# A change to a kernel

A Trainium2 kernel in raw Bass. Each change is traced through the code before it is run; then its result is given, and at the end why.

## The inputs

From the reference program:

~~~python
D_MODEL = 2048
BATCH = 1
SEQ = 256
DEPTH = 1
HEAD_DIM = 128
A_Q_HEADS = 8
A_KV_HEADS = 2
A_GROUP = A_Q_HEADS // A_KV_HEADS
WINDOW = 128
A_BLOCK = 128
B_HEADS = 8
GRID_W = 64
WIN_H = 8
WIN_W = 16
Q_COL_BLOCK = 16
K_COL_SPAN = Q_COL_BLOCK + WIN_W
D_FF = 5632
CONV_W = 3
ROPE_THETA = 10000.0
EPS = 1e-6
NEG = -1e30
A_Q_DIM = A_Q_HEADS * HEAD_DIM
A_KV_DIM = A_KV_HEADS * HEAD_DIM
B_DIM = B_HEADS * HEAD_DIM
IN_SPLITS = [A_Q_DIM, A_KV_DIM, A_KV_DIM, B_DIM, B_DIM, B_DIM, D_MODEL, D_MODEL]
IN_COLS = sum(IN_SPLITS)
NSA_HEADS = 8
NSA_KV_GROUPS = 2
NSA_HG = NSA_HEADS // NSA_KV_GROUPS
NSA_DK = 128
NSA_WIDTH = NSA_HEADS * NSA_DK
KV_W = NSA_KV_GROUPS * NSA_DK
CMP_BLOCK = 32
CMP_STRIDE = 16
SEL_BLOCK = 64
SEL_TOPN = 16
WINDOW_2 = 512
Q_BLOCK = 128
FORCE = 1e4
NEG_2 = -1e30
RET_HEADS = 4
RET_DK = 256
RET_DV = 256
RET_WIDTH = RET_HEADS * RET_DV
RET_CHUNK = 128
ROPE_BASE = 10000.0
GN_EPS = 1e-6
MIX_WIDTH = NSA_WIDTH + RET_WIDTH
T5_BUCKETS = 32
def setup_inputs(seed=0):
    out = dict(first_inputs(seed))
    for name, value in second_inputs(seed + 1).items():
        if name != "x":
            out[name + "_2"] = value
    return out
def setup_inputs(seed=0):
    import zlib
    import numpy as np
    out = dict(_drawn_inputs(seed))
    spreads = {}
    factors = {'norm_mix': 7.425,
     'a_q_norm': 8.0,
     'a_k_norm': 8.0,
     'a_sink': 8.0,
     'b_q_norm': 8.0,
     'b_k_norm': 8.0,
     'b_rpb': 3.307,
     'conv_b': 40.488,
     'cmp_pe_k_2': 64.0,
     'cmp_b1_k_2': 200.0,
     'cmp_b1_v_2': 200.0,
     'norm_ffn': 8.0,
     'norm_mix_pre_2': 4.097,
     'cmp_w1_k_2': 4.323,
     'cmp_w2_k_2': 4.268,
     'cmp_pe_v_2': 38.485,
     't5_bias_2': 7.441,
     'norm_mix_post_2': 51.546,
     'norm_mlp_pre_2': 39.886,
     'norm_mlp_post_2': 53.074}
    for name, (base, spread) in spreads.items():
        noise = np.random.default_rng([zlib.crc32(name.encode()), seed]).standard_normal(out[name].shape)
        drawn = base * np.exp(spread * noise) if base else spread * noise
        out[name] = __import__('jax').numpy.asarray(drawn.astype(out[name].dtype))
    for name, factor in factors.items():
        out[name] = (out[name] * factor).astype(out[name].dtype)
    return out
~~~

## The kernel

This version passes the check below. Parts that the changes do not touch are left out, as marked.

~~~python
import math
import numpy as np
import concourse.bass as bass
from concourse import mybir
F32 = mybir.dt.float32
F32R = mybir.dt.float32r
ACT = mybir.ActivationFunctionType
ALU = mybir.AluOpType
AX = mybir.AxisListType
P = 128
SEQ = 256
NT = SEQ // P
D = 2048
KC = D // P
DFF1 = 5632
DFF2 = 8192
EPS = 1e-6
# ... lines 18 to 20 left out
COLS = 512
RAW_SLOTS = 4
SPLIT_SLOTS = 4
AHEAD = 3
# ... lines 25 to 28 left out
RET_BLOCKS = 8
N_GATES = 24
RET_HEADS, RET_D = 4, 256
NCMP, CMP_BLOCK, CMP_STRIDE = 15, 32, 16
UP1_PASSES = [(0, 4), (4, 4), (8, 3)]
UP2_PASSES = 4
# ... lines 35 to 48 left out
S_RET = S_IN2 + 8 * IN2_BLOCKS
S_OUT2 = S_RET + 8 * RET_BLOCKS
S_UP2, S_DOWN2 = [], []
# ... lines 52 to 56 left out
N_STEPS = _s
# ... lines 58 to 63 left out
R_RET = R_IN2 + IN2_BLOCKS
R_OUT2 = R_RET + RET_BLOCKS
R_DOWN2 = [R_OUT2 + 4 + 4 * i for i in range(UP2_PASSES)]
# ... lines 67 to 71 left out
C_UP2 = [22 + 4 * i for i in range(UP2_PASSES)]
T_MERGE, T_FFN1, T_MIX2, T_RETO, T_MLP2 = 0, 8, 16, 24, 28
Q_GAIN = {"mix1": 0, "ffn1": 16, "mix2": 32, "mlp2": 48}
Q_BQ, Q_BK = 64, 65
Q_CONVW = 66
Q_CONVB = Q_CONVW + 3 * 88
Q_B1K = Q_CONVB + 88
Q_B1V = Q_B1K + 1
Q_PEK = Q_B1V + 1
Q_PEV = Q_PEK + CMP_BLOCK
# ... lines 82 to 87 stand in the diff
    def __init__(self, eng, sem):
        self.eng, self.sem, self.n, self.past = eng, sem, 0, 0
# ... lines 90 to 94 left out
    def link(self, ins):
        self.n += 1
        ins.then_inc(self.sem, 1)
        self.eng.wait_ge(self.sem, self.past + self.n)
def shape_constants():
# ... lines 100 to 104 left out
    def tiles(m):
# ... lines 106 to 148 left out
def build(nc, a, out, scratch, scratch_cols, scratch_scales):
# ... lines 150 to 154 left out
    x_rows = at("x_rows", [P, NT, D], 0)
    ot = at("ot", [P, KC, SEQ], 0)
    raw = [at(f"raw{i}", [P, 4, COLS], 16 + 8 * i) for i in range(RAW_SLOTS)]
    wh = [at(f"wh{i}", [P, 2, COLS], 48 + 4 * i, F32R) for i in range(SPLIT_SLOTS)]
    wl = [at(f"wl{i}", [P, 2, COLS], 64 + 4 * i, F32R) for i in range(SPLIT_SLOTS)]
    ha = at("ha", [P, KC, 2, SEQ], 80, F32R)
    hb = at("hb", [P, KC, 2, SEQ], 112, F32R)
# ... lines 162 to 179 left out
    rows = at("rows", [P, NT, D], 148)
# ... lines 181 to 185 left out
    y_rows = rows
    gain_row = at("gain_row", [P, D], 184)
# ... lines 188 to 228 left out
    ident = at("ident", [P, P], small)
    par = at("par", [P, Q_COLS], small + 0.5)
    sums = at("sums", [P, 16], small + 2.5)
    rstd = at("rstd", [P, 16], small + 2.5625)
    neghalf = at("neghalf", [P, 32], small + 2.625)
# ... lines 234 to 245 left out
    squares = at("squares", [P, COLS], 218)
    part = at("part", [P, 6, NT, 4], small + 3.625)
# ... lines 248 to 250 left out
    last_gained = at("last_gained", [P, NT, COLS], 16)
    unused = at("unused", [P, 4], small + 3.5625)
    rsb = at("rsb", [P, 2, 4], small + 3.5)
    psum = nc.alloc_psum_tensor("psum", [P, 8, COLS], F32)
# ... lines 255 to 273 stand in the diff
    bias_in = [nc.alloc_semaphore(f"bias_in{i}") for i in range(2)]
    t5_bias_in = [nc.alloc_semaphore(f"t5_bias_in{i}") for i in range(2)]
# ... lines 276 to 279 left out
    (hi_done, lo_done, mm_done, row_free, chan_free) = (
        sem[n] for n in ("hi_done", "lo_done", "mm_done", "row_free", "chan_free"))
# ... lines 282 to 293 left out
    QK_BANK, SC_BANK, PT_BANK, O_BANK = 4, 5, 6, 7
    def row_bank(g):
        for first in R_DOWN1[:2] + R_DOWN2:
            if first <= g < first + 4:
                return 2 * (g - first)
        return 6 if g == R_OUT1 + 3 else 2 * (g % 2)
    def fill_bank(F):
        return 4 + F % 2 if F in (T_FFN1 + 6, T_FFN1 + 7) else 4 + F % 4
# ... lines 302 to 308 left out
    def _(sp):
# ... lines 310 to 352 left out
        for u in range(4, 12):
            b, j = u // 4, u % 4
            weight_load(u, 0, w_in[:, 4 * j:4 * j + 4, b * COLS:(b + 1) * COLS])
            if b == 1:
                cols = slice(j * COLS, (j + 1) * COLS)
                sp.dma_start(x_rows[:, :, cols], x_view[:, :, cols]).then_inc(x_rows_in[j], 16)
            elif j == 0:
                sp.dma_start(ident[:], a["ident"]).then_inc(sem["ident_in"], 16)
# ... lines 361 to 388 left out
                weight_load(S_BRANCH // 2 + j, i, w[:, 4 * (j % 2):4 * (j % 2) + 4, bass.ds(i * COLS, COLS)])
# ... lines 390 to 397 stand in the diff
            sp.wait_ge(sem["scales_out"], 32 * (use + 1))
            sp.dma_start(rstd_row[:], bass.AP(scratch_scales.tensor, SEQ * use, [[0, P], [1, SEQ]])
                         ).then_inc(sem["rstd_row_ok"], 16)
        wu = view("w_up")
        for (j0, n), su, sd in zip(UP1_PASSES, S_UP1, S_DOWN1):
            peeled = 0
            if j0 == 0:
# ... lines 405 to 411 stand in the diff
                    col = (j // 4) * DFF1 + (j0 + peeled) * COLS
                    u = su // 2 + j
                    sp.wait_ge(lo_done, 2 * (u - RAW_SLOTS) + 2 + 16 * i)
                    sp.dma_start(raw[u % RAW_SLOTS][:], wu[:, 4 * (j % 4):4 * (j % 4) + 4,
                                                           bass.ds(i * COLS + col, COLS)]
# ... lines 417 to 447 left out
                sp.wait_ge(sem["t5_rows_ok"], 1)
                sp.dma_start(scratch, t5_rows[:]).then_inc(sem["t5_st"], 16)
                sp.wait_ge(sem["t5_cols_ok"], 1)
                sp.dma_start(scratch_cols.rearrange("(c p) h -> p c h", p=P), t5_cols[:]).then_inc(sem["t5_st"], 16)
            if u == 12:
                sp.wait_ge(sem["t5_st"], 32)
                sp.dma_start(cmp_dist[:], bass.AP(scratch_cols.tensor, 8, [[8, P], [128, 23], [1, 8]])
                             ).then_inc(sem["cmp_dist_in"], 16)
# ... lines 456 to 460 left out
        def t5_bias(h):
# ... lines 462 to 464 left out
                sp.wait_ge(sem["t5_mm"], 2)
            for t in range(NT):
                src = bass.AP(scratch.tensor, 512 * h + P * t + 1, [[1, P], [1, SEQ]])
# ... lines 468 to 479 left out
        for j in range(4):
            weight_load(S_OUT2 // 2 + j, 0, w_out2[:, 4 * j:4 * j + 4, 0:COLS])
        sp.wait_ge(sem["at_osb"], outs_before(NH))
        sp.dma_start(gain_row[:], bass.AP(a["norm_mix_post_2"].tensor, 0, [[0, P], [1, D]])
                     ).then_inc(sem["grow_in"], 16)
        column_blocks(S_OUT2 + 8, "w_out_2", 0, 4, COLS, 3)
# ... lines 486 to 492 stand in the diff
            if p == UP2_PASSES - 1:
                sp.wait_ge(sem["gained"], 4)
                sp.wait_ge(row_free, FREE + R_OUT2 + 4)
                sp.dma_start(gain_row[:], bass.AP(a["norm_mlp_post_2"].tensor, 0, [[0, P], [1, D]])
# ... lines 497 to 510 stand in the diff
        pool.memset(neghalf[:], -0.5).then_inc(sem["consts_set"], 1)
        for i in range(FREE):
            pool.memset(unused[:, i:i + 1], 0.0).then_inc(row_free, 1)
            pool.memset(unused[:, 2 + i:3 + i], 0.0).then_inc(chan_free, 1)
        pool.wait_ge(sem["consts_set"], 1)
        def inverse_root(dst, src, scale, n, done):
            chain.link(pool.tensor_scalar(dst, src, scale, EPS, ALU.mult, ALU.add))
            pool.tensor_tensor(dst, dst, neghalf[:, 0:n], ALU.pow).then_inc(done, 1)
        def norm(n):
            pool.wait_ge(sem["norm_ss"], 8 * n + 8)
# ... lines 521 to 532 stand in the diff
        pool.wait_ge(sem["near_in"], 16)
        def masked_bias(h):
            pool.wait_ge(bias_in[h % 2], 64 * (h // 2 + 1))
            pool.tensor_tensor(bias[h % 2][:], bias[h % 2][:], near[:], ALU.add).then_inc(sem["bias_ok"], 1)
# ... lines 537 to 544 left out
        for p in range(2):
            pool.memset(u_pad[p][:, :, 0:1], 0.0).then_inc(sem["cmask_in"], 1)
            pool.memset(u_pad[p][:, :, SEQ + 1:SEQ + 2], 0.0).then_inc(sem["cmask_in"], 1)
        norm(2)
# ... lines 549 to 557 stand in the diff
        def ahead(step, i=0, m=0):
            q = step + AHEAD
            if q < 8 and q % 2 == 0:
                act.wait_ge(raw_first[q // 2], 16)
            else:
                act.wait_ge(raw_in[q // 2 % RAW_SLOTS], 16 * (q // 8 + 1) + 16 * m * i)
            if q >= SPLIT_SLOTS:
                act.wait_ge(mm_done, q - SPLIT_SLOTS + 1 + 8 * m * i)
            act.activation(wh[q % SPLIT_SLOTS][:], raw[q // 2 % RAW_SLOTS][:, 2 * (q % 2):2 * (q % 2) + 2, :],
                           ACT.Copy).then_inc(hi_done, 1)
        def row_blocks(step0, g0, n, per, evac, extra=None):
            if per != 8 or extra:
                for b in range(n):
                    for j in range(per):
                        ahead(step0 + per * b + j)
                        if extra:
                            extra(b, j)
                    evac(b, g0 + b, step0 + per * (b + 1), 0, 0)
                return
            if n % 2:
                for j in range(8):
                    ahead(step0 + j)
                evac(0, g0, step0 + 8, 0, 0)
            with act.Fori(0, n // 2) as i:
                for b in (n % 2, n % 2 + 1):
                    for j in range(8):
                        ahead(step0 + 8 * b + j, i, 2)
                    evac(b, g0 + b, step0 + 8 * (b + 1), i, 2)
        def copy_rows(dst, n, b0=0):
            def evac(b, g, end, i, m):
                act.wait_ge(mm_done, end + 8 * m * i)
                for t in range(NT):
                    ins = act.activation(dst[:, b + b0 + m * i, t, :], psum[:, 2 * (g % 2) + t, :], ACT.Copy,
                                         scale=rstd[:, 2 * n + t:2 * n + t + 1])
# ... lines 592 to 598 left out
                    act.wait_ge(sem["norm_ss"], 8 * n + 2 * c + t)
                act.activation(squares[:], src[:, t, c * COLS:(c + 1) * COLS], ACT.Square,
                               accum_out=part[:, n, t, c:c + 1]).then_inc(sem["norm_ss"], 1)
        def fill_hi(dst, fill0, f, gain):
            F = fill0 + f
            act.wait_ge(sem["tr_full"], F + 1)
            for k in (2 * f, 2 * f + 1):
                ins = act.activation(dst[:, k, 0, :], psum[:, fill_bank(F), SEQ * (k % 2):SEQ * (k % 2) + SEQ],
                                     ACT.Copy, scale=par[:, Q_GAIN[gain] + k:Q_GAIN[gain] + k + 1])
            ins.then_inc(sem["tr_hi"], 1)
# ... lines 609 to 670 left out
        act.wait_ge(sem["consts_set"], 1)
        act.activation(squares[:, 0:32], neghalf[:], ACT.Copy).then_inc(sem["act_warm"], 1)
        act.wait_ge(sem["act_warm"], 1)
# ... lines 674 to 691 left out
                act.wait_ge(sem["norm_rs"], 1)
# ... lines 693 to 700 left out
                           ).then_inc(sem["ot_hi"], 1)
# ... lines 702 to 710 left out
        def merged_hi(n):
            for f in range(2):
                F = T_MERGE + 2 * n + f
                act.wait_ge(sem["tr_full"], F + 1)
                act.activation(hb[:, 2 * (F - T_MERGE):2 * (F - T_MERGE) + 2, 0, :],
                               psum[:, 4 + F % 4, :].rearrange("p (a b) -> p a b", a=2), ACT.Copy
                               ).then_inc(sem["tr_hi"], 1)
# ... lines 718 to 730 left out
                    ins.then_inc(sem["sig_done"], 1)
# ... lines 732 to 736 left out
        row_blocks(S_OUT1, R_OUT1, 4, 8, no_evac, extra=out1_hook)
        def up1_stage(p, j, v, pair, i):
            if j == 0:
                act.wait_ge(sem["cmask_in"], 4)
# ... lines 741 to 790 left out
        def pair(bank, n=2 * SEQ, rows=P):
# ... lines 792 to 802 left out
                act.wait_ge(sem["t5_mm"], 2)
                act.activation(t5_cols[:].rearrange("p c h -> p (c h)"), psum[:, 6, 0:32], ACT.Copy
                               ).then_inc(sem["t5_cols_ok"], 1)
# ... lines 806 to 816 left out
                               ).then_inc(sem["hid_copied"], 1)
# ... lines 818 to 824 left out
                act.wait_ge(sem["hid_tr"], 1)
# ... lines 826 to 845 left out
                act.wait_ge(sem["kall_mm"], 1)
                act.wait_ge(sem["t5_st"], 32)
                act.activation(k_all[:, 0:2, :], pair(4), ACT.Copy).then_inc(sem["kall_ok"], 1)
# ... lines 849 to 855 left out
                    act.wait_ge(sem["norm_rs"], 3)
# ... lines 857 to 861 left out
                act.wait_ge(sem["kall_mm"], 2)
                act.activation(k_all[:, 2:4, :], pair(4), ACT.Copy).then_inc(sem["kall_ok"], 1)
# ... lines 864 to 881 left out
                               ).then_inc(sem["ot_hi"], 1)
            if s % 8 == 7:
                copy_rows(ret, 2)(s // 8, R_RET + s // 8, S_RET + s + 1, 0, 0)
        def mix_stage(b, j):
            if b:
                if j == 4:
                    sum_squares(3, rows, b - 1)
                return
            if j == 0:
                act.wait_ge(row_free, FREE + R_RET + RET_BLOCKS)
                act.activation(ret[:, 7, :, :], ret[:, 7, :, :], ACT.Silu).then_inc(sem["silu_g"], 1)
            if j in (1, 4):
                for f in range(2 * (j == 4), 2 * (j == 4) + 2):
                    F = T_RETO + f
# ... lines 896 to 914 stand in the diff
                act.activation(u_sum[:], psum[:, 4 * (c % 2):4 * (c % 2) + 4, 0:SEQ], ACT.Copy
                               ).then_inc(sem["usum_done"], 1)
            if j == 3:
                act.wait_ge(sem["act_ready"], 11 + c + 1 + 4 * i)
                act.activation(ha[:, 4 * (c % 4):4 * (c % 4) + 4, 0, :], u_act[:], ACT.Copy).then_inc(sem["hb_hi"], 1)
# ... lines 920 to 930 stand in the diff
                    if 1 <= b < 5:
                        up2_stage(j, 4 * p + b - 1, i)
# ... lines 933 to 949 stand in the diff
    @block.vector
    def _(dve):
        chain = Chain(dve, sem["dve_chain"])
        def ahead(step, i=0, m=0):
            q = step + AHEAD
            dve.wait_ge(hi_done, q + 1 + 8 * m * i)
            dve.tensor_tensor(wl[q % SPLIT_SLOTS][:], raw[q // 2 % RAW_SLOTS][:, 2 * (q % 2):2 * (q % 2) + 2, :],
                              wh[q % SPLIT_SLOTS][:].bitcast(F32), ALU.subtract).then_inc(lo_done, 1)
        def row_blocks(step0, g0, n, per, evac, extra=None):
            if per != 8 or extra or n == 4:
                for b in range(n):
                    for j in range(per):
                        ahead(step0 + per * b + j)
                        if extra:
                            extra(b, j)
                    evac(b, g0 + b, step0 + per * (b + 1), 0, 0)
                return
            if n % 2:
                for j in range(8):
                    ahead(step0 + j)
                evac(0, g0, step0 + 8, 0, 0)
            with dve.Fori(0, n // 2) as i:
                for b in (n % 2, n % 2 + 1):
                    for j in range(8):
                        ahead(step0 + 8 * b + j, i, 2)
                    evac(b, g0 + b, step0 + 8 * (b + 1), i, 2)
        def no_evac(b, g, end, i, m):
            pass
        def fill_lo(dst, fill0, f, gain):
            F = fill0 + f
            dve.wait_ge(sem["tr_hi"], F + 1)
            for k in (2 * f, 2 * f + 1):
                col = Q_GAIN[gain] + k
                ins = dve.scalar_tensor_tensor(
                    dst[:, k, 1, :], psum[:, fill_bank(F), SEQ * (k % 2):SEQ * (k % 2) + SEQ], par[:, col:col + 1],
                    dst[:, k, 0, :].bitcast(F32), ALU.mult, ALU.subtract)
            ins.then_inc(sem["tr_lo"], 1)
# ... lines 987 to 990 left out
            dve.wait_ge(sem["tr_hi"], F + 1)
            dve.tensor_tensor(dst[:, :, 1, :], psum[:, 4 + F % 4, :].rearrange("p (a b) -> p a b", a=2),
                              dst[:, :, 0, :].bitcast(F32), ALU.subtract).then_inc(sem["tr_lo"], 1)
# ... lines 994 to 1114 left out
            dve.wait_ge(sem["ot_hi"], c + 1)
            dve.tensor_tensor(ha[:, 2 * c:2 * c + 2, 1, :], ot[:, 2 * c:2 * c + 2, :],
                              ha[:, 2 * c:2 * c + 2, 0, :].bitcast(F32), ALU.subtract).then_inc(sem["ot_lo"], 1)
# ... lines 1118 to 1145 left out
            dve.wait_ge(sem["sig_done"], n + 1)
            if n >= 2:
                dve.wait_ge(sem["tr_full"], T_MERGE + 2 * n - 2)
# ... lines 1149 to 1160 left out
                              ).then_inc(sem["merge_rows"], 1)
        def add_rows(dst, add=True):
# ... lines 1163 to 1177 left out
        row_blocks(S_OUT1, R_OUT1, 4, 8, add_rows(x_rows), extra=enter_ffn1)
# ... lines 1179 to 1252 left out
                dve.wait_ge(sem["t5_in"], 80)
                dve.wait_ge(sem["t5_mm"], 1)
                dve.tensor_tensor(t5_rows[:], psum[0:8, 7, :], t5_ahead[:], ALU.add).then_inc(sem["t5_rows_ok"], 1)
# ... lines 1256 to 1270 left out
                dve.wait_ge(sem["cmp_dist_in"], 16)
# ... lines 1272 to 1328 left out
        for s in range(8 * RET_BLOCKS):
# ... lines 1330 to 1356 left out
            if 58 <= s < 62:
                c = s - 58
                dve.wait_ge(sem["ot_hi"], 8 + c + 1)
                dve.tensor_tensor(ha[:, 2 * c:2 * c + 2, 1, :], mix_t[:, 2 * c:2 * c + 2, :],
                                  ha[:, 2 * c:2 * c + 2, 0, :].bitcast(F32), ALU.subtract).then_inc(sem["ot_lo"], 1)
        def gain_rows(n, c, loads):
            dve.wait_ge(sem["norm_ss"], 8 * n + 2 * c + 2)
            dve.wait_ge(sem["grow_in"], 16 * loads)
            cols = slice(c * COLS, (c + 1) * COLS)
# ... lines 1366 to 1387 stand in the diff
                normalised(3)
            if j == 1:
                gated(2)
                gated(3)
# ... lines 1392 to 1416 stand in the diff
                dve.tensor_tensor(u_sum[:], psum[:, 4 * (c % 2):4 * (c % 2) + 4, SEQ:2 * SEQ], u_sum[:], ALU.add
                                  ).then_inc(chan_free, 1)
            if j == 1:
                dve.wait_ge(chan_free, FREE + C_UP2[0] + c + 1 + 4 * i)
# ... lines 1421 to 1427 left out
            if j == 4:
                dve.wait_ge(sem["hb_hi"], 11 + c + 1 + 4 * i)
                h = ha[:, 4 * (c % 4):4 * (c % 4) + 4, :, :]
                dve.tensor_tensor(h[:, :, 1, :], u_act[:], h[:, :, 0, :].bitcast(F32), ALU.subtract
                                  ).then_inc(sem["hb_lo"], 1)
# ... lines 1433 to 1460 stand in the diff
        ff2_pass(0)
# ... lines 1462 to 1484 stand in the diff
            if q == 0:
                pe.wait_ge(sem["lo_first"], 1)
            else:
                pe.wait_ge(lo_done, q + 1 + 8 * m * i)
            s = q % SPLIT_SLOTS
            for c in range(2):
                if q == 0 and c == 1:
                    pe.wait_ge(lo_done, 1)
                for t in range(NT):
                    acc = psum[:, row_bank(g) + t, :]
                    hi = src[:, chunks[c], 0, t * P:(t + 1) * P]
                    lo = src[:, chunks[c], 1, t * P:(t + 1) * P]
                    pe.matmul(acc, hi, wh[s][:, c, :], start=first and c == 0, stop=False)
# ... lines 1498 to 1503 stand in the diff
                for j in range(per):
                    if ready:
                        ready(j)
                    rows_step(q0 + j, i, m, src, (2 * j, 2 * j + 1), g, j == 0, j == per - 1)
                    if extra:
                        extra(b, j)
            if per != 8 or extra or n == 4:
                for b in range(n):
                    one(b, g0 + b, step0 + per * b, 0, 0)
                return
            if n % 2:
                one(0, g0, step0, 0, 0)
            with pe.Fori(0, n // 2) as i:
                for b in (n % 2, n % 2 + 1):
                    one(b, g0 + b, step0 + 8 * b, i, 2)
        def channel_step(q, i, m, v, j, src):
# ... lines 1520 to 1544 left out
                pe.wait_ge(sem["tr_lo"], F - 1 if F in (T_FFN1 + 6, T_FFN1 + 7) else F - 3)
# ... lines 1546 to 1548 left out
            ins.then_inc(sem["tr_full"], 1)
# ... lines 1550 to 1561 left out
            return lambda j: pe.wait_ge(sem["tr_lo"], fill0 + j + 1)
# ... lines 1563 to 1594 left out
                    pe.wait_ge(sem["kall_ok"], 1 if kind == "slc" else 2)
# ... lines 1596 to 1640 left out
                        pe.wait_ge(sem["ot_lo"], 4 * br + j + 1)
# ... lines 1642 to 1647 left out
                    pe.wait_ge(sem["merge_rows"], n)
# ... lines 1649 to 1654 left out
                pe.wait_ge(sem["merge_rows"], 4)
# ... lines 1656 to 1658 left out
                pe.wait_ge(sem["tr_lo"], T_FFN1 + 4)
            enter_ffn1(b, j)
        row_blocks(S_OUT1, R_OUT1, 4, 8, hb, split_by(T_MERGE), extra=out1_hook)
# ... lines 1662 to 1670 left out
        def first_pair(step0, c0, src, fill0, rows_early, rows_before, extra):
            pe.wait_ge(row_free, FREE + rows_early)
            pe.wait_ge(chan_free, FREE + c0 - 1)
            for j in range(8):
                pe.wait_ge(sem["tr_lo"], fill0 + j + 1)
                channel_step(step0 + j, 0, 0, 0, j, src)
                extra(j)
            pe.wait_ge(row_free, FREE + rows_before)
            pe.wait_ge(chan_free, FREE + c0)
            for j in range(8):
                channel_step(step0 + 8 + j, 0, 0, 1, j, src)
        def hb_by(base, per_count):
            return lambda j: pe.wait_ge(sem["hb_lo"], base + (2 * j + 1) // 4 + 1)
# ... lines 1684 to 1716 left out
        def four_transposes(bank, src, rows=P):
# ... lines 1718 to 1727 left out
                pe.wait_ge(sem["tr_lo"], T_MIX2 + j + 1)
# ... lines 1729 to 1735 left out
                pe.wait_ge(sem["t5_in"], 80)
                pe.matmul(psum[0:8, 7, :], t5_tab[:], t5_up[:], start=True, stop=True).then_inc(sem["t5_mm"], 1)
# ... lines 1738 to 1740 left out
                ins.then_inc(sem["t5_mm"], 1)
# ... lines 1742 to 1748 left out
                pe.wait_ge(sem["t5_rows_ok"], 1)
# ... lines 1750 to 1770 left out
                pe.wait_ge(sem["t5_cols_ok"], 1)
# ... lines 1772 to 1776 left out
                pe.wait_ge(sem["hid_copied"], 2)
# ... lines 1778 to 1780 left out
                ins.then_inc(sem["hid_tr"], 1)
# ... lines 1782 to 1810 left out
                four_transposes(4, lambda c, t: proj2[:, 3, t, c * HD:(c + 1) * HD]).then_inc(sem["kall_mm"], 1)
# ... lines 1812 to 1816 left out
                        pe.wait_ge(sem["kall_ok"], 1)
# ... lines 1818 to 1867 left out
                four_transposes(4, lambda c, t: proj2[:, 4, t, c * HD:(c + 1) * HD]).then_inc(sem["kall_mm"], 1)
# ... lines 1869 to 1873 left out
        def ret_fills(f0):
            pe.wait_ge(sem["ro_ok"], RET_HEADS if f0 else 1)
            pe.wait_ge(sem["ro_gated"], f0 + 2)
            for f in (f0, f0 + 1):
                transposes(T_RETO + f, lambda c, t: ret_o[:, t, (2 * f + c) * P:(2 * f + c + 1) * P])
        def mix_ready(j):
            if j < 4:
                pe.wait_ge(sem["ot_lo"], 8 + j + 1)
# ... lines 1882 to 1899 stand in the diff
            channel_blocks(S_UP2[p] + 16 * peeled, C_UP2[p] + 2 * peeled, 2 - peeled, hb, rows_before)
            pe.wait_ge(chan_free, FREE + C_UP2[p] + 3)
            for b in range(4):
                g = R_DOWN2[p] + b
# ... lines 1904 to 1912 stand in the diff
DRAM_INPUTS = ["x", "w_in", "a_q_norm", "a_k_norm", "a_sink", "b_rpb", "w_branch_a", "w_branch_b", "w_out", "w_up",
               "w_down", "w_in_2", "cmp_w1_k_2", "cmp_w2_k_2", "cmp_w1_v_2", "cmp_w2_v_2", "t5_bias_2", "w_out_2",
               "norm_mix_post_2", "w_up_2", "w_down_2", "norm_mlp_post_2"]
def kernel(**inputs):
# ... lines 1917 to 1927 left out
    scratch = nc.dram_tensor("distance_rows", (8, 512), F32, kind="Internal").ap()
# ... lines 1929 to 1933 left out
~~~

## The check

Each version is built for the chip and then run in the instruction-level simulator with its race detector on. The run must end, and the outputs must be finite and agree with the reference within bounds. A version can fail by a data race, a semaphore race, a deadlock, NaN or inf, wrong values, a read of memory that it has not written, or a refusal by the build. The simulator fills memory that was never written with NaN and refuses most reads of bytes that still belong to an earlier tile.

## Change 1, to the kernel above

~~~diff
--- before.py
+++ after.py
@@ -82,6 +82,7 @@
 Q_COLS = Q_PEV + CMP_BLOCK
 SLOT = 3
 RET_START = SLOT * 17
+FIRST_FILLS = 3
 FREE = 2
 KB = 1024
 class Chain:
@@ -255,19 +256,18 @@
     names = """
       par_in par_rest warm_set raw_k0 xt_hi xt_lo ident_in hi_first lo_first cos1_in sin1_in again_in band_in near_in sink_in xre_in
       hi_done lo_done mm_done row_free chan_free
-      act_chain dve_chain pool_chain pe_chain consts_set act_warm
+      act_chain dve_chain pool_chain consts_set act_warm
       norm_ss norm_rs tr_full tr_hi tr_lo scales_out rstd_row_ok gained
       an_ss an_rs a_ready bn_ss bn_rs bn_ok
       bias_ok at_qk at_qksb at_sc at_s at_nm at_p at_pn at_pt at_ptsb at_o at_osb
-      sig_done merge_rows ot_hi ot_lo x_ready
+      sig_done merge_rows ot_hi ot_lo
       half_ok u_scaled tap_done conv_mid conv_done silu_done act_ready hb_hi hb_lo usum_done
-      row_done
       wg_in wg_hi wg_lo gate_mm gate_half gate_sum gate_tr gate_ok
-      t5_in t5_mm t5_rows_ok t5_cols_ok t5_st cmp_dist_in cb_ok hid_copied hid_tr kall_mm kall_ok
+      t5_in t5_mm t5_rows_ok t5_cols_ok t5_st cmp_dist_in hid_copied hid_tr kall_mm kall_ok
       kvt_mm kvt_ok qall_mm qall_ok cin_ok w2_in hid_mm hid_ok kv_mm kv_ok
       cs_mm cs_ok cs_exp cs_p cpt_mm cpt_ok
       rtab_in rope_ok silu_g rq_mm rq_ok rk_mm rk_ok rs_mm rp_ok ro_mm ro_stat ro_rs ro_ok ro_gated
-      post_ok last_gained y_first var_ok grow_in out_in y_rows_ok cmask_in sync_bank
+      first_tile post_first tile0_full tile0_hi tile0_lo post_ok last_gained y_last var_ok grow_in out_in cmask_in
     """.split()
     sem = {n: nc.alloc_semaphore(n) for n in names}
     raw_in = [nc.alloc_semaphore(f"raw_in{i}") for i in range(RAW_SLOTS)]
@@ -390,8 +390,8 @@
         sp.wait_ge(sem["ot_lo"], 8)
         sp.dma_start(x_rows[:], x_view).then_inc(sem["xre_in"], 16)
         column_blocks(S_OUT1, "w_out", 0, 4, 0, 4)
-        def scale_row(n, use):
-            sp.wait_ge(sem["norm_rs"], n + 1)
+        def scale_row(n, use, roots):
+            sp.wait_ge(sem["norm_rs"], roots)
             for t in range(NT):
                 to = bass.AP(scratch_scales.tensor, SEQ * use + P * t, [[1, P], [1, 1]])
                 sp.dma_start(to, rstd[:, 2 * n + t:2 * n + t + 1]).then_inc(sem["scales_out"], 16)
@@ -405,7 +405,7 @@
                 for j in range(8):
                     weight_load(su // 2 + j, 0, wu[:, 4 * (j % 4):4 * (j % 4) + 4,
                                                    j // 4 * DFF1:j // 4 * DFF1 + COLS])
-                scale_row(1, 0)
+                scale_row(1, 0, 2)
                 su, peeled = su + 16, 1
             with sp.Fori(0, n - peeled) as i:
                 for j in range(8):
@@ -486,7 +486,7 @@
         for p in range(UP2_PASSES):
             if p == 0:
                 column_blocks(S_UP2[0], "w_up_2", 0, 4, 0, 2)
-                scale_row(4, 1)
+                scale_row(4, 1, 6)
                 column_blocks(S_UP2[0] + 16, "w_up_2", 0, 4, 2 * COLS, 2)
             else:
                 column_blocks(S_UP2[p], "w_up_2", 0, 4, 4 * p * COLS, 4)
@@ -497,14 +497,15 @@
                              ).then_inc(sem["grow_in"], 16)
             column_blocks(S_DOWN2[p], "w_down_2", 16 * p, 4, 0, 4)
         o = out.rearrange("o (t p) n -> p (o t) n", p=P)
-        for c in range(3):
-            sp.wait_ge(sem["post_ok"], 8 + c + 1)
+        sp.wait_ge(sem["post_ok"], 8 + 3)
+        sp.dma_start(o[:, 0, 0:3 * COLS], x_rows[:, 0, 0:3 * COLS]).then_inc(sem["out_in"], 16)
+        sp.wait_ge(sem["post_ok"], 8 + 4)
+        sp.dma_start(o[:, 0, 3 * COLS:], x_rows[:, 0, 3 * COLS:]).then_inc(sem["out_in"], 16)
+        for c in range(4):
             cols = slice(c * COLS, (c + 1) * COLS)
-            sp.dma_start(o[:, :, cols], x_rows[:, :, cols]).then_inc(sem["out_in"], 16)
-        for t in range(NT):
-            sp.wait_ge(sem["post_ok"], 11 + t + 1)
-            sp.dma_start(o[:, t, 3 * COLS:], x_rows[:, t, 3 * COLS:]).then_inc(sem["out_in"], 16)
-        sp.wait_ge(sem["out_in"], 16 * 5)
+            sp.wait_ge(sem["post_ok"], 12 + c + 1)
+            sp.dma_start(o[:, 1, cols], x_rows[:, 1, cols]).then_inc(sem["out_in"], 16)
+        sp.wait_ge(sem["out_in"], 16 * 6)
     @block.gpsimd
     def _(pool):
         chain = Chain(pool, sem["pool_chain"])
@@ -521,12 +522,12 @@
             chain.link(pool.tensor_tensor(pairs[:], part[:, n, :, 0:2], part[:, n, :, 2:4], ALU.add))
             chain.link(pool.tensor_tensor(sums[:, 2 * n:2 * n + 2], pairs[:, :, 0], pairs[:, :, 1], ALU.add))
             inverse_root(rstd[:, 2 * n:2 * n + 2], sums[:, 2 * n:2 * n + 2], 1.0 / D, 2, sem["norm_rs"])
-        def late_root(n, count):
-            pool.wait_ge(sem["norm_ss"], 8 * n + 6)
-            pool.tensor_tensor(unused[:, 0:2], neghalf[:, 0:2], neghalf[:, 0:2], ALU.mult)
+        def late_root(n, count, tiles):
+            pool.wait_ge(sem["norm_ss"], 8 * n + 6 + tiles[0])
+            chain.link(pool.tensor_tensor(unused[:, 0:2], neghalf[:, 0:2], neghalf[:, 0:2], ALU.mult))
             pool.wait_ge(sem["var_ok"], count)
-            r = rstd[:, 2 * n:2 * n + 2]
-            pool.tensor_tensor(r, r, neghalf[:, 0:2], ALU.pow).then_inc(sem["norm_rs"], 1)
+            r = rstd[:, 2 * n + tiles[0]:2 * n + tiles[-1] + 1]
+            pool.tensor_tensor(r, r, neghalf[:, 0:len(tiles)], ALU.pow).then_inc(sem["norm_rs"], 1)
         norm(0)
         pool.wait_ge(sem["an_ss"], 1)
         inverse_root(rsq[:, 0:24], ssq[:, 0:24], 1.0 / HD, 24, sem["an_rs"])
@@ -549,9 +550,11 @@
         for r in range(RET_HEADS):
             pool.wait_ge(sem["ro_stat"], r + 1)
             inverse_root(grs[:, r % 2, :], bag[:, r % 2, :, 1], 1.0, 2, sem["ro_rs"])
-        late_root(3, 1)
+        for t in range(NT):
+            late_root(3, 1 + t, (t,))
         norm(4)
-        late_root(5, 2)
+        for t in range(NT):
+            late_root(5, 3 + t, (t,))
     @block.scalar
     def _(act):
         chain = Chain(act, sem["act_chain"])
@@ -896,19 +899,41 @@
                     act.wait_ge(sem["tr_full"], F + 1)
                     act.activation(ha[:, 8 + 2 * f:10 + 2 * f, 0, :], pair(4 + F % 4), ACT.Copy
                                    ).then_inc(sem["tr_hi"], 1)
-        def mix_rows(b, g, end, i, m):
-            act.wait_ge(mm_done, end)
-            if b == 3:
-                for t in range(NT):
-                    act.wait_ge(sem["norm_ss"], 8 * 3 + 6 + t)
-                    if t:
-                        act.wait_ge(sem["gained"], 4)
-                    act.activation(squares[:], psum[:, 2 * (g % 2) + t, :], ACT.Square,
-                                   accum_out=part[:, 3, t, 3:4]).then_inc(sem["norm_ss"], 1)
-                return
-            act.activation(rows[:, :, b * COLS:(b + 1) * COLS], psum[:, 2 * (g % 2):2 * (g % 2) + 2, :],
-                           ACT.Copy).then_inc(row_free, 1)
-        row_blocks(S_OUT2, R_OUT2, 4, 8, mix_rows, extra=mix_stage)
+        def mix_rows(b):
+            act.wait_ge(mm_done, S_OUT2 + 8 * (b + 1))
+            bank = row_bank(R_OUT2 + b)
+            act.activation(rows[:, :, b * COLS:(b + 1) * COLS], psum[:, bank:bank + 2, :], ACT.Copy
+                           ).then_inc(row_free, 1)
+        def mix_square(t):
+            act.wait_ge(sem["norm_ss"], 8 * 3 + 6 + t)
+            act.activation(squares[:], psum[:, row_bank(R_OUT2 + 3) + t, :], ACT.Square,
+                           accum_out=part[:, 3, t, 3:4]).then_inc(sem["norm_ss"], 1)
+        def tile_hi(f, t):
+            act.wait_ge(*((sem["tr_full"], T_MLP2 + f + 1) if t else (sem["tile0_full"], f + 1)))
+            for k in (2 * f, 2 * f + 1):
+                col = SEQ * (k % 2) + P * t
+                ins = act.activation(hb[:, k, 0, P * t:P * t + P], psum[:, fill_bank(T_MLP2 + f), col:col + P],
+                                     ACT.Copy, scale=par[:, Q_GAIN["mlp2"] + k:Q_GAIN["mlp2"] + k + 1])
+            ins.then_inc(sem["tr_hi" if t else "tile0_hi"], 1)
+        for b in range(4):
+            for j in range(8 if b < 3 else 5):
+                ahead(S_OUT2 + 8 * b + j)
+                mix_stage(b, j)
+            if b < 3:
+                mix_rows(b)
+        act.wait_ge(sem["first_tile"], 1)
+        mix_square(0)
+        ahead(S_OUT2 + 29)
+        tile_hi(0, 0)
+        ahead(S_OUT2 + 30)
+        tile_hi(1, 0)
+        tile_hi(2, 0)
+        ahead(S_OUT2 + 31)
+        act.wait_ge(mm_done, S_OUT2 + 32)
+        mix_square(1)
+        ahead(S_UP2[0])
+        for f in range(FIRST_FILLS):
+            tile_hi(f, 1)
         def up2_stage(j, c, i):
             if j == 0:
                 act.wait_ge(mm_done, S_UP2[0] + 8 * (c % 4 + 1) + 64 * (c // 4) + 64 * i)
@@ -920,11 +945,11 @@
         def ff2_pass(p, i=0):
             for b in range(8):
                 for j in range(8):
-                    if S_UP2[p] + 8 * b + j + AHEAD < N_STEPS:
+                    if S_UP2[p] + 8 * b + j + AHEAD < N_STEPS and (p, b, j) != (0, 0, 0):
                         ahead(S_UP2[p] + 8 * b + j, i, 8)
                     if p == 0 and b == 0:
-                        if j < 6:
-                            fill_hi(hb, T_MLP2, 2 + j, "mlp2")
+                        if j < 5:
+                            fill_hi(hb, T_MLP2, FIRST_FILLS + j, "mlp2")
                         if 2 <= j < 6:
                             act.wait_ge(sem["post_ok"], 2 * (j - 2) + 2)
                             sum_squares(4, x_rows, j - 2)
@@ -933,17 +958,12 @@
                     if p == UP2_PASSES - 1 and b > 4 and j == 4:
                         act.wait_ge(row_free, FREE + R_DOWN2[p] + b - 4)
                         sum_squares(5, y_rows, b - 5)
-        fill_hi(hb, T_MLP2, 0, "mlp2")
-        fill_hi(hb, T_MLP2, 1, "mlp2")
         ff2_pass(0)
         with act.Fori(0, UP2_PASSES - 2) as i:
             ff2_pass(1, i)
         ff2_pass(UP2_PASSES - 1)
         for t in range(NT):
-            if t:
-                act.wait_ge(row_free, FREE + R_DOWN2[-1] + 4)
-            else:
-                act.wait_ge(sem["y_first"], 1)
+            act.wait_ge(sem["y_last"], t + 1)
             act.wait_ge(sem["norm_ss"], 8 * 5 + 6 + t)
             act.activation(squares[:], y_rows[:, t, 3 * COLS:], ACT.Square, accum_out=part[:, 5, t, 3:4]
                            ).then_inc(sem["norm_ss"], 1)
@@ -1366,22 +1386,14 @@
             dve.tensor_tensor(rows[:, :, cols], rows[:, :, cols],
                               gain_row[:, cols].unsqueeze(1).to_broadcast([P, NT, COLS]), ALU.mult
                               ).then_inc(sem["gained"], 1)
-        def mean_square(n):
-            dve.wait_ge(sem["norm_ss"], 8 * n + 8)
-            r = rstd[:, 2 * n:2 * n + 2]
-            chain.link(dve.reduce_sum(sums[:, 2 * n:2 * n + 2], part[:, n, :, :], AX.X))
-            dve.tensor_scalar(r, sums[:, 2 * n:2 * n + 2], 1.0 / D, EPS, ALU.mult, ALU.add
-                              ).then_inc(sem["var_ok"], 1)
         def add_normed(n, cols, tiles=range(NT)):
             for t in tiles:
                 ins = dve.scalar_tensor_tensor(x_rows[:, t, cols], rows[:, t, cols], rstd[:, 2 * n + t:2 * n + t + 1],
                                                x_rows[:, t, cols], ALU.mult, ALU.add)
             ins.then_inc(sem["post_ok"], 1)
-        def add_mixed(f):
-            add_normed(3, slice(f * SEQ, (f + 1) * SEQ))
         def mix_stage(b, j):
             if b:
-                if j == 6:
+                if j == (4 if b == 3 else 6):
                     gain_rows(3, b - 1, 1)
                 return
             if j == 0:
@@ -1392,25 +1404,56 @@
             if j in (2, 5):
                 for f in range(2 * (j == 5), 2 * (j == 5) + 2):
                     plain_lo(ha[:, 8 + 2 * f:10 + 2 * f], T_RETO + f)
-        row_blocks(S_OUT2, R_OUT2, 4, 8, no_evac, extra=mix_stage)
-        last = 2 * ((R_OUT2 + 3) % 2)
-        dve.wait_ge(mm_done, S_OUT2 + 32)
-        dve.wait_ge(sem["grow_in"], 16)
-        dve.tensor_tensor(rows[:, 1, 3 * COLS:], psum[:, last + 1, :], gain_row[:, 3 * COLS:], ALU.mult
-                          ).then_inc(sem["gained"], 1)
-        dve.wait_ge(sem["norm_ss"], 8 * 3 + 7)
-        dve.tensor_tensor(rows[:, 0, 3 * COLS:], psum[:, last, :], gain_row[:, 3 * COLS:], ALU.mult
-                          ).then_inc(row_free, 1)
-        mean_square(3)
+        last = slice(3 * COLS, D)
+        def tile_mean_square(n, t):
+            dve.wait_ge(sem["norm_ss"], 8 * n + 6 + t + 1)
+            r = rstd[:, 2 * n + t:2 * n + t + 1]
+            chain.link(dve.reduce_sum(sums[:, 2 * n + t:2 * n + t + 1], part[:, n, t, :], AX.X))
+            dve.tensor_scalar(r, sums[:, 2 * n + t:2 * n + t + 1], 1.0 / D, EPS, ALU.mult, ALU.add
+                              ).then_inc(sem["var_ok"], 1)
+        def mix_columns(t):
+            tile_mean_square(3, t)
+            dve.tensor_tensor(rows[:, t, last], psum[:, row_bank(R_OUT2 + 3) + t, :], gain_row[:, last], ALU.mult
+                              ).then_inc(row_free if t else sem["gained"], 1)
+        def add_tile(f, t):
+            cols = slice(f * SEQ, (f + 1) * SEQ)
+            dve.scalar_tensor_tensor(x_rows[:, t, cols], rows[:, t, cols], rstd[:, 6 + t:7 + t],
+                                     x_rows[:, t, cols], ALU.mult, ALU.add
+                                     ).then_inc(sem["post_ok" if t else "post_first"], 1)
+        def tile_lo(f, t):
+            dve.wait_ge(*((sem["tr_hi"], T_MLP2 + f + 1) if t else (sem["tile0_hi"], f + 1)))
+            for k in (2 * f, 2 * f + 1):
+                col = SEQ * (k % 2) + P * t
+                gain = Q_GAIN["mlp2"] + k
+                ins = dve.scalar_tensor_tensor(
+                    hb[:, k, 1, P * t:P * t + P], psum[:, fill_bank(T_MLP2 + f), col:col + P], par[:, gain:gain + 1],
+                    hb[:, k, 0, P * t:P * t + P].bitcast(F32), ALU.mult, ALU.subtract)
+            ins.then_inc(sem["tr_lo" if t else "tile0_lo"], 1)
+        for b in range(4):
+            for j in range(8 if b < 3 else 5):
+                ahead(S_OUT2 + 8 * b + j)
+                mix_stage(b, j)
+        mix_columns(0)
+        ahead(S_OUT2 + 29)
         dve.wait_ge(sem["norm_rs"], 4)
         dve.wait_ge(sem["gained"], 4)
+        for f in range(FIRST_FILLS):
+            add_tile(f, 0)
+        ahead(S_OUT2 + 30)
+        tile_lo(0, 0)
+        ahead(S_OUT2 + 31)
+        tile_lo(1, 0)
+        tile_lo(2, 0)
+        mix_columns(1)
+        add_tile(3, 0)
+        dve.wait_ge(sem["norm_rs"], 5)
         dve.wait_ge(row_free, FREE + R_OUT2 + 4)
-        add_mixed(0)
-        add_mixed(1)
-        add_mixed(2)
-        fill_lo(hb, T_MLP2, 0, "mlp2")
-        add_mixed(3)
-        fill_lo(hb, T_MLP2, 1, "mlp2")
+        for f in range(FIRST_FILLS):
+            add_tile(f, 1)
+        ahead(S_UP2[0])
+        for f in range(FIRST_FILLS):
+            tile_lo(f, 1)
+        add_tile(3, 1)
         def up2_stage(j, c, i):
             if j == 0:
                 dve.wait_ge(sem["usum_done"], c + 1 + 4 * i)
@@ -1433,28 +1476,24 @@
         def ff2_pass(p, i=0):
             for b in range(8):
                 for j in range(8):
-                    if S_UP2[p] + 8 * b + j + AHEAD < N_STEPS:
+                    if S_UP2[p] + 8 * b + j + AHEAD < N_STEPS and (p, b, j) != (0, 0, 0):
                         ahead(S_UP2[p] + 8 * b + j, i, 8)
                     if p == 0 and b == 0:
-                        if j < 6:
-                            fill_lo(hb, T_MLP2, 2 + j, "mlp2")
+                        if j < 5:
+                            fill_lo(hb, T_MLP2, FIRST_FILLS + j, "mlp2")
                         if j < 4:
-                            add_mixed(4 + j)
+                            add_tile(4 + j, 0)
+                            add_tile(4 + j, 1)
                     if 1 <= b < 5:
                         up2_stage(j, 4 * p + b - 1, i)
                     if p == UP2_PASSES - 1 and b > 4 and j == 6:
                         gain_rows(5, b - 5, 2)
-                if b >= 4:
+                if 4 <= b < 7 or (b == 7 and p < UP2_PASSES - 1):
                     g = R_DOWN2[p] + b - 4
                     cols = slice((b - 4) * COLS, (b - 3) * COLS)
                     dve.wait_ge(mm_done, S_UP2[p] + 8 * b + 8 + 64 * i)
                     acc = psum[:, row_bank(g):row_bank(g) + 2, :]
-                    if g == R_DOWN2[-1] + 3:
-                        dve.tensor_tensor(y_rows[:, 0, cols], acc[:, 0, :], y_rows[:, 0, cols], ALU.add
-                                          ).then_inc(sem["y_first"], 1)
-                        dve.tensor_tensor(y_rows[:, 1, cols], acc[:, 1, :], y_rows[:, 1, cols], ALU.add
-                                          ).then_inc(row_free, 1)
-                    elif p == 0:
+                    if p == 0:
                         dve.tensor_copy(y_rows[:, :, cols], acc).then_inc(row_free, 1)
                     else:
                         dve.tensor_tensor(y_rows[:, :, cols], acc, y_rows[:, :, cols], ALU.add).then_inc(row_free, 1)
@@ -1462,23 +1501,34 @@
         with dve.Fori(0, UP2_PASSES - 2) as i:
             ff2_pass(1, i)
         ff2_pass(UP2_PASSES - 1)
-        last = slice(3 * COLS, D)
-        dve.wait_ge(sem["y_first"], 1)
         dve.wait_ge(sem["grow_in"], 32)
-        dve.tensor_tensor(last_gained[:, 0, :], rows[:, 0, last], gain_row[:, last], ALU.mult
-                          ).then_inc(sem["last_gained"], 1)
-        mean_square(5)
-        dve.wait_ge(row_free, FREE + R_DOWN2[-1] + 4)
-        dve.tensor_tensor(last_gained[:, 1, :], rows[:, 1, last], gain_row[:, last], ALU.mult
-                          ).then_inc(sem["last_gained"], 1)
-        dve.wait_ge(sem["norm_rs"], 6)
         dve.wait_ge(sem["gained"], 7)
-        for c in range(3):
-            add_normed(5, slice(c * COLS, (c + 1) * COLS))
-        dve.wait_ge(sem["last_gained"], 2)
-        for t in range(NT):
+        def last_columns(t):
+            if t == 0:
+                dve.wait_ge(sem["first_tile"], 1)
+            else:
+                dve.wait_ge(mm_done, N_STEPS)
+            dve.tensor_tensor(y_rows[:, t, last], psum[:, row_bank(R_DOWN2[-1] + 3) + t, :], y_rows[:, t, last],
+                              ALU.add).then_inc(sem["y_last"], 1)
+            dve.wait_ge(sem["y_last"], t + 1)
+            dve.tensor_tensor(last_gained[:, t, :], y_rows[:, t, last], gain_row[:, last], ALU.mult
+                              ).then_inc(sem["last_gained"], 1)
+        def add_last(t):
+            dve.wait_ge(sem["last_gained"], t + 1)
             dve.scalar_tensor_tensor(x_rows[:, t, last], last_gained[:, t, :], rstd[:, 10 + t:11 + t],
                                      x_rows[:, t, last], ALU.mult, ALU.add).then_inc(sem["post_ok"], 1)
+        last_columns(0)
+        tile_mean_square(5, 0)
+        dve.wait_ge(sem["norm_rs"], 7)
+        for c in range(3):
+            add_normed(5, slice(c * COLS, (c + 1) * COLS), (0,))
+        last_columns(1)
+        add_last(0)
+        tile_mean_square(5, 1)
+        dve.wait_ge(sem["norm_rs"], 8)
+        for c in range(3):
+            add_normed(5, slice(c * COLS, (c + 1) * COLS), (1,))
+        add_last(1)
     @block.tensor
     def _(pe):
         def rows_step(q, i, m, src, chunks, g, first, last):
@@ -1498,6 +1548,25 @@
                     pe.matmul(acc, hi, wl[s][:, c, :], start=False, stop=False)
                     ins = pe.matmul(acc, lo, wh[s][:, c, :], start=False, stop=last and c == 1)
             ins.then_inc(mm_done, 1)
+        def tile_by_tile(q0, src, g, ready, extra=None):
+            for t in range(NT):
+                acc = psum[:, row_bank(g) + t, :]
+                for j in range(4, 8):
+                    if t == 0:
+                        ready(j)
+                        pe.wait_ge(lo_done, q0 + j + 1)
+                    s = (q0 + j) % SPLIT_SLOTS
+                    for c in range(2):
+                        hi, lo = (src[:, 2 * j + c, part, t * P:(t + 1) * P] for part in range(2))
+                        pe.matmul(acc, hi, wh[s][:, c, :], start=False, stop=False)
+                        pe.matmul(acc, hi, wl[s][:, c, :], start=False, stop=False)
+                        ins = pe.matmul(acc, lo, wh[s][:, c, :], start=False, stop=j == 7 and c == 1)
+                    if t:
+                        ins.then_inc(mm_done, 1)
+                        if extra:
+                            extra(j)
+                if t == 0:
+                    ins.then_inc(sem["first_tile"], 1)
         def row_blocks(step0, g0, n, per, src, ready=None, extra=None):
             def one(b, g, q0, i, m):
                 pe.wait_ge(row_free, g + 1 + m * i)
@@ -1882,18 +1951,74 @@
             else:
                 pe.wait_ge(sem["tr_lo"], T_RETO + j - 4 + 1)
         ret_fills(0)
-        row_blocks(S_OUT2, R_OUT2, 4, 8, ha, mix_ready,
-                   extra=lambda b, j: ret_fills(2) if (b, j) == (0, 3) else None)
+        def first_tile_fill(f):
+            pe.wait_ge(sem["tr_lo"], T_MLP2 + f - 3)
+            pe.wait_ge(sem["post_first"], f + 1)
+            for c in range(2):
+                col = (2 * f + c) * P
+                ins = pe.transpose(psum[:, fill_bank(T_MLP2 + f), SEQ * c:SEQ * c + P], x_rows[:, 0, col:col + P], ident[:])
+            ins.then_inc(sem["tile0_full"], 1)
+        def second_tile_fill(f):
+            pe.wait_ge(sem["tile0_lo"], f + 1)
+            pe.wait_ge(sem["post_ok"], f + 1)
+            for c in range(2):
+                col = (2 * f + c) * P
+                ins = pe.transpose(psum[:, fill_bank(T_MLP2 + f), SEQ * c + P:SEQ * c + 2 * P], x_rows[:, 1, col:col + P],
+                                   ident[:])
+            ins.then_inc(sem["tr_full"], 1)
         def mixed_fill(f):
             pe.wait_ge(sem["post_ok"], f + 1)
             x_fill(T_MLP2, f)
-        for f in range(3):
-            mixed_fill(f)
-        pe.wait_ge(sem["norm_ss"], 32)
-        def later_groups(j):
+        def first_fills(j):
+            if j == 6:
+                for f in range(FIRST_FILLS):
+                    first_tile_fill(f)
+        for b in range(4):
+            g = R_OUT2 + b
+            pe.wait_ge(row_free, g + 1)
+            for j in range(8 if b < 3 else 4):
+                mix_ready(j)
+                rows_step(S_OUT2 + 8 * b + j, 0, 0, ha, (2 * j, 2 * j + 1), g, j == 0, j == 7)
+                if (b, j) == (0, 3):
+                    ret_fills(2)
+        tile_by_tile(S_OUT2 + 24, ha, R_OUT2 + 3, mix_ready, first_fills)
+        def up2_part(j, t, columns):
+            s = (S_UP2[0] + j) % SPLIT_SLOTS
+            rows_t = slice(P * t, P * t + P)
+            for c in range(2):
+                for d in columns:
+                    pe.matmul(psum[:, d, :].rearrange("p (a b) -> p a b", a=2)[:, :, rows_t],
+                              wh[s][:, c, P * d:P * d + P], hb[:, 2 * j + c, :, rows_t],
+                              start=(t, j, c) == (0, 0, 0), stop=False)
+            for c in range(2):
+                for d in columns:
+                    ins = pe.matmul(psum[:, d, rows_t], wl[s][:, c, P * d:P * d + P], hb[:, 2 * j + c, 0, rows_t],
+                                    start=False, stop=False)
+            return ins
+        pe.wait_ge(row_free, FREE + R_OUT2 + 3)
+        pe.wait_ge(sem["gained"], 4)
+        pe.wait_ge(chan_free, FREE + C_UP2[0] - 1)
+        for j in range(FIRST_FILLS):
+            pe.wait_ge(lo_done, S_UP2[0] + j + 1)
+            pe.wait_ge(sem["tile0_lo"], j + 1)
+            up2_part(j, 0, range(3))
+        second_tile_fill(0)
+        pe.wait_ge(row_free, FREE + R_OUT2 + 4)
+        for j in range(FIRST_FILLS):
+            up2_part(j, 0, (3,))
+        for f in range(1, FIRST_FILLS):
+            second_tile_fill(f)
+        for j in range(8):
+            pe.wait_ge(sem["tr_lo"], T_MLP2 + j + 1)
+            if j < FIRST_FILLS:
+                up2_part(j, 1, range(4)).then_inc(mm_done, 1)
+            else:
+                channel_step(S_UP2[0] + j, 0, 0, 0, j, hb)
             if j < 5:
-                mixed_fill(3 + j)
-        first_pair(S_UP2[0], C_UP2[0], hb, T_MLP2, R_OUT2 + 4, R_OUT2 + 4, later_groups)
+                mixed_fill(FIRST_FILLS + j)
+        pe.wait_ge(chan_free, FREE + C_UP2[0])
+        for j in range(8):
+            channel_step(S_UP2[0] + 8 + j, 0, 0, 1, j, hb)
         rows_before = R_OUT2 + 4
         for p in range(UP2_PASSES):
             peeled = 1 if p == 0 else 0
@@ -1904,9 +2029,12 @@
                 pe.wait_ge(row_free, g + 1)
                 if b == 2:
                     pe.wait_ge(chan_free, FREE + C_UP2[p] + 4)
-                for j in range(8):
+                ends = g == R_DOWN2[-1] + 3
+                for j in range(4 if ends else 8):
                     hb_by(11 + 4 * p, 4)(j)
                     rows_step(S_DOWN2[p] + 8 * b + j, 0, 0, ha, (2 * j, 2 * j + 1), g, j == 0, j == 7)
+                if ends:
+                    tile_by_tile(S_DOWN2[p] + 8 * b, ha, g, hb_by(11 + 4 * p, 4))
             rows_before = R_DOWN2[p] + 4
     block.__exit__(None, None, None)
 CONST_SHAPES = shape_constants()
~~~

### Trace

1. Hunks in order.
- Constants: `FIRST_FILLS = 3`.
- Names: `pe_chain`, `x_ready`, `row_done`, `cb_ok`, `y_first`, `y_rows_ok`, `sync_bank` go. `first_tile`, `post_first`, `tile0_full/hi/lo`, `y_last` come.
- SP: `scale_row` takes the root count (2 and 6). Output leaves in six DMAs, waits on `post_ok` 11, 12, 13..16, and `out_in` 96.
- Pool: `late_root` works per tile, on `var_ok` 1..4 and `norm_rs`.
- ACT: `mix_rows`, `mix_square`, `tile_hi`, with unrolled steps around `S_OUT2`. The end waits on `y_last`.
- DVE: `tile_mean_square`, `mix_columns`, `add_tile`, `tile_lo`. The last `w_down_2` block moves into `last_columns(t)` and `add_last(t)`.
- PE: `tile_by_tile`, `first_tile_fill`, `second_tile_fill`, `up2_part`. `tile_by_tile` is called in the last out2 block and in the last down block.

2. Root counts. `norm(0..2)` give `norm_rs` 3, the two `late_root(3, ...)` give 4 and 5, `norm(4)` gives 6, and the last two give 7 and 8. The waits are 4, 5, 6 (SP), 7 and 8. `var_ok` climbs 1..4 against 1, 2, 3, 4. `norm(4)` waits `norm_ss` 40, then `late_root(5, ...)` waits 46 and 47. The counts agree.

3. Output. Final `post_ok` starts at 8, from eight `add_tile(f, 1)`. Tile 0 gives 9, 10, 11, then `add_last(0)` gives 12. Tile 1 gives 13..16. SP sends tile 0 columns 0:1536 at 11, the rest at 12, and tile 1 column c at 13+c. Six DMAs times 16 is 96, as waited.

4. Weight slots in the out2 tail. Let S = `S_OUT2`. ACT's j = 4 of b = 3 makes q = S+31 and waits `mm_done` S+28, which the four `rows_step` calls supply. PE then holds slots for S+28..S+31 through tile 0 without incrementing `mm_done`, and signals `first_tile` = 1. ACT's `ahead(S_OUT2 + 29)` needs `mm_done` S+29, given by tile 1, j = 4. `ahead(+30)` needs S+30 (j = 5) and `ahead(+31)` needs S+31 (j = 6). No slot is overwritten while tile 1 still needs it.

5. Could the fills at tile 1, j = 6 deadlock? PE waits `post_first` 1..3. DVE needs `norm_ss` 31 from `mix_square(0)` (after `first_tile` 1), then `hi_done` for q = S+32 (needs S+29, already given), `norm_rs` 4 and `gained` 4. None needs PE's j = 7. PE gets its three increments and ends with `mm_done` S+32, on which ACT's `mix_square(1)` depends. DVE's `mix_columns(1)` follows at `norm_ss` 32. The chain advances.

6. PSUM in this stretch. PE writes banks 0..2 in `up2_part(j, 0, range(3))`. The block's accumulator banks follow `row_bank(R_OUT2 + 3)`; the value of `R_OUT2` is in left out lines. The split of waits fits 2 and 3: `gained` 4 comes from `mix_columns(0)` after the ACT square of tile 0, and `row_free` `FREE + R_OUT2 + 4` from `mix_columns(1)`. Bank 3 is written only after the latter. The removed `pe.wait_ge(sem["norm_ss"], 32)` is covered, since `mix_columns(1)` itself waits 32.

7. Does the split accumulation lose or pick up values? `start` is true at (t, j, c) = (0, 0, 0) for each bank. The Trainium skill's PSUM page says this clears the bits of the whole 2 KiB bank over the written quadrants. Tile 1's first matmul lands in columns 128..255 and 384..511 with clear bits and overwrites; the following ones add. Tile 0's columns keep their data.

8. Transpose banks 4, 5, 6. `first_tile_fill(f)` waits `tr_lo` `T_MLP2 + f - 3`, that is 25, 26, 27, releasing fills 24..26 of the same banks. `second_tile_fill(f)` waits `tile0_lo` f+1, so ACT and DVE have finished with tile 0. `mixed_fill(3)` reads both tiles at `post_ok` 4. `add_tile(3, 0)` precedes `add_tile(3, 1)` on DVE's strict FIFO, with further waits between them. Closed by `pe.wait_ge(sem["post_ok"], f + 1)`.

9. The last down block. `ends` is true for g = `R_DOWN2[-1] + 3`; PE runs j = 0..3, then `tile_by_tile(S_DOWN2[p] + 8 * b, ha, g, ...)`. `row_bank` gives 2*3 = 6, so tile 0 accumulates in bank 6 and tile 1 in bank 7. Tile 0 ends with `ins.then_inc(sem["first_tile"], 1)`.
What is the semaphore then? The out2 call already took it to 1, and nothing printed clears it. This increment takes it to 2. DVE waits `dve.wait_ge(sem["first_tile"], 1)` in `last_columns(0)`, already met since out2.

10. Does another wait close it? Before `last_columns(0)` DVE has the following.
- The evacuation at b = 6, which waits `mm_done` for relative step 56.
- `ahead` at b = 7 up to j = 4: relative q = 63, whose `hi_done` rests on ACT's wait `mm_done` relative 60, that is only j = 0..3 of the block.
- `gain_rows(5, 2, 2)`, which rests on `norm_ss` 46. ACT's `sum_squares(5, y_rows, 2)` for it needs `row_free` of block index 2 only.
- `grow_in` 32 and `gained` 7, neither tied to the last block's tile 0.
The old `mm_done` wait is gone because the branch now excludes b = 7 in the last pass. So nothing orders the tile-0 matmuls of j = 4..7 before DVE's `tensor_tensor(y_rows[:, 0, last], psum[:, 6, :], ...)`.

11. Consequence. DVE reads bank 6 on all partitions while PE may still write it with 24 matmuls of tile 0. By the skill's PSUM page, a TensorE write and a VectorE read in one bank and quadrant collide. Data read early would also be a partial sum. The `lo_done` waits in `tile_by_tile` hold only PE and make the overlap likelier. Tile 1 is ordered, by `mm_done` `N_STEPS`.

12. Remaining places. `y_last` is 1 and 2, matched by ACT's t+1, and `last_gained` by its own waits. `gain_row` is reloaded only after `row_free` `FREE + R_OUT2 + 4`, which covers both `mix_columns`. No other printed fault stands.

13. Weighing. The out2 stretch holds by its waits. The stale threshold of 1 on a semaphore that reaches 2 leaves the bank 6 read unordered on every schedule, so the race detector should report a PSUM data race before any output comparison. It is not a semaphore race: both increments come from PE in order, and the wait is simply too low. The forecast is a data race at the final down block.

Verdict before the run: it fails with a data race (chance of passing: 4 in 100).

### Result

The version failed with a data race.

~~~text
PsumBankConflict: PSUM bank conflict (core 0): DVE READ(psum) and the earlier PE WRITE(psum) both use PSUM bank 6, partitions 0-31, and nothing orders them: the earlier instruction is PE instruction #12202 and engine DVE is only synchronized with PE instructions through #12182.
Prior Instruction I-19847 :  PE Matmult out=[dt.float32@psum_set+3072:[[4096, 128], [1, 512]]] in=[dt.float32r@wl3_62_set:[[1024, 128], [1, 512]], dt.float32r@ha_63_set+7168:[[8192, 128], [1, 128]]] start_tensor_calc=False stop_tensor_calc=False tile_size=(128, 128) tile_position=(0, 0) 
Current Instruction I-8963 : DVE TensorTensor wait:S[first_tile]>=1 out=[dt.float32@rows_89_set+1536:[[4096, 128], [1, 512]]] in=[dt.float32@psum_set+3072:[[4096, 128], [1, 512]], dt.float32@rows_89_set+1536:[[4096, 128], [1, 512]]] op=AluOpType.add  update:S[y_last]++1
~~~

## Trying a fix

Steps 9 and 10 of the trace found this fault. The message's DVE read is the `TensorTensor` waiting `first_tile` >= 1 and updating `y_last`; its PE write to bank 6 is the last block's tile 0. The second increment makes the count 2, so the wait must ask for 2.

~~~diff
--- before.py
+++ after.py
@@ -1506,5 +1506,5 @@
         def last_columns(t):
             if t == 0:
-                dve.wait_ge(sem["first_tile"], 1)
+                dve.wait_ge(sem["first_tile"], 2)
             else:
                 dve.wait_ge(mm_done, N_STEPS)
~~~

`first_tile` reaches 2 only when the last tile-0 matmul of the final down block completes, so the DVE read of bank 6 follows every write of that bank. PE waits for nothing from `last_columns(0)` or behind it before the end of tile 0, so no deadlock arises. ACT's wait for 1 stands before the second increment, which itself follows that stage through later counts. The risk left is a fault that the early stop hid in the tail. Chance of passing: 88 in 100.

The patched version passed the check.

The run confirms that a wait for 2 orders the bank 6 read after tile 0, with no second fault in the simulator; the patched version was not run on a chip. The patch cures the fault and adds no more order than needed: PE can still run tile 1, in bank 7, while DVE reads and finishes tile 0's columns from bank 6. ACT's wait for 1 belongs to the first call and stays, so no other place needs mending.

## Why change 1 failed

The rule is the Trainium skill's PSUM page: TensorE and VectorE may not touch one bank and quadrant at once. Before the change, the evacuation's `mm_done` wait at b = 7 covered the whole last block. A chip could be harmed as well: where the two accesses overlap, the page gives `PSUM_COLLISION` and wrong read data, and without a collision the sum could be partial. Chip behaviour is not run.

The trace in hindsight. The trace's forecast was right. Steps 9 and 10 decided it: the count 1 then 2, and the check that DVE's other waits reach only `mm_done` relative 60. Recounted: `norm_ss` 46, `row_free` of block index 2, 4 x 2 x 3 = 24 matmuls in tile 0 of j = 4..7, banks 6 and 7. All hold.

Step 6 left the value of `R_OUT2` open, because its lines are left out. The patched version keeps the out2 tail, root counts, output counts and split accumulation of steps 2 to 8, which settles those doubts for the simulator only.

To carry over. When a helper that increments a never-cleared semaphore once per call is called more than once, count the semaphore across the calls and check that each consumer waits for at least the total after its own call, or is held by another wait that reaches as far. Where an evacuation moves out of a loop, list the completion wait that leaves with it and see that the new wait reaches as far as the last write of what the evacuation reads.
